# A change to a kernel

A Trainium2 kernel in Tile. Each change is traced through the code before it is run; then its result is given, and at the end why.

## The inputs

From the reference program:

~~~python
D_MODEL = 1024
BATCH = 1
SEQ = 256
DEPTH = 2
PLE_DIM = 256
DIFF_HEADS = 8
DIFF_HEAD_DIM = 64
DIFF_V_DIM = 2 * DIFF_HEAD_DIM
MLA_HEADS = 8
MLA_Q_RANK = 384
MLA_KV_RANK = 256
MLA_NOPE_DIM = 64
MLA_ROPE_DIM = 32
MLA_V_DIM = 64
ROPE_THETA = 10000.0
REL_BUCKETS = 32
REL_MAX_DIST = 128
DENSE_FF = 2816
N_EXPERTS = 8
TOP_K = 2
EXPERT_FF = 3584
EXPERT_BLOCK = 128
Q_BLOCK = 128
EPS = 1e-5
DEEPNORM_ALPHA = (2.0 * DEPTH) ** 0.25
DEEPNORM_BETA = (8.0 * DEPTH) ** -0.25
N_DENSE = (DEPTH + 1) // 2
N_MOE = DEPTH // 2
DIFF_Q_COLS = DIFF_HEADS * 2 * DIFF_HEAD_DIM
DIFF_K_COLS = DIFF_HEADS * 2 * DIFF_HEAD_DIM
DIFF_V_COLS = DIFF_HEADS * DIFF_V_DIM
GATE_COLS = 2 * D_MODEL
IN_SIZES = (DIFF_Q_COLS, DIFF_K_COLS, DIFF_V_COLS, MLA_Q_RANK, MLA_KV_RANK, MLA_ROPE_DIM, GATE_COLS)
IN_SPLIT_IDX = [sum(IN_SIZES[:j + 1]) for j in range(len(IN_SIZES) - 1)]
IN_COLS = sum(IN_SIZES)
kernel_name = "hybrid_diffattn_mla_gated_moe_deepnorm"
~~~

The reference program's inputs, by name, type and shape:

~~~text
x: float32 [1, 256, 1024]
p: float32 [2, 1, 256, 256]
positions: int32 [1, 256]
rel_bias_table: float32 [32, 8]
w_in: float32 [2, 1024, 5792]
b_gate: float32 [2, 2048]
lambda_q1: float32 [2, 64]
lambda_k1: float32 [2, 64]
lambda_q2: float32 [2, 64]
lambda_k2: float32 [2, 64]
diff_subln_g: float32 [2, 128]
mla_q_norm_g: float32 [2, 384]
w_uq: float32 [2, 384, 768]
mla_kv_norm_g: float32 [2, 256]
w_ukv: float32 [2, 256, 1024]
w_branch_diff: float32 [2, 1024, 1024]
w_branch_mla: float32 [2, 512, 1024]
w_out: float32 [2, 1024, 1024]
ln_mix_g: float32 [2, 1024]
ln_mix_b: float32 [2, 1024]
dense_w1: float32 [1, 1024, 2816]
dense_w3: float32 [1, 1024, 2816]
dense_w2: float32 [1, 2816, 1024]
router_w: float32 [1, 1024, 8]
expert_w1: float32 [1, 8, 1024, 3584]
expert_w3: float32 [1, 8, 1024, 3584]
expert_w2: float32 [1, 8, 3584, 1024]
w_ple_gate: float32 [2, 1024, 1024]
w_ple_proj: float32 [2, 256, 1024]
ln_ffn_g: float32 [2, 1024]
ln_ffn_b: float32 [2, 1024]
~~~

## The kernel

This version passes the check below. Parts that the changes do not touch are left out, as marked.

~~~python
import contextlib
import math
import numpy as np
import concourse.bass as bass
import concourse.tile as tile
from concourse import mybir
from concourse.masks import make_identity
F32 = mybir.dt.float32
F32R = mybir.dt.float32r
BF16 = mybir.dt.bfloat16
I32 = mybir.dt.int32
U32 = mybir.dt.uint32
# ... lines 13 to 15 left out
PSUM = bass.MemoryType.PSUM
D = 1024
T = 256
DEPTH = 2
KC = D // 128
H = 8
FF = 2816
NE = 8
EF = 3584
EPS = 1e-5
ALPHA = (2.0 * DEPTH) ** 0.25
NEG = -1e30
MLA_SCALE = 96.0 ** -0.5
MAGIC = 12582912.0
RSQRT_MAGIC = float(0x5F3759DF - (1 << 22) - (1 << 30))
C_DQ, C_DK, C_DV, C_CQ, C_G = 0, 1024, 2048, 3072, 3744
BLK = (slice(0, 128), slice(128, 384))
MM_BUFS = 4
# ... lines 34 to 44 stand in the diff
        m, e = math.frexp(x)
        p = math.ldexp(round(math.ldexp(m, bits)), e - bits)
        out.append(p)
        x -= p
    return out
def shape_consts():
    inv = np.power(10000.0, -(np.arange(16, dtype=np.float64) / 16.0)).astype(np.float32)
    b = np.arange(32)
    big = 2.0 ** 30
    n = np.arange(0, 4096)
    large = 16 + (np.log(np.maximum(n, 1).astype(np.float32) / np.float32(16))
                  / np.float32(math.log(8.0)) * np.float32(16)).astype(np.int32)
    bucket = np.where(n < 16, n, np.minimum(large, 31))
    lo = np.array([np.min(n[bucket == i]) for i in b], np.float64)
    hi = np.array([np.max(n[bucket == i]) for i in b], np.float64)
    lo[0], hi[31] = -big, big
    c = np.zeros((128, 18), np.float32)
    c[:, 0] = np.tile(lo, 4)
    c[:, 1] = np.tile(hi, 4)
    c[:, 2:18] = inv[None, :]
    return c
class Net:
    def __init__(self, tc, ins, consts, out, tap=None):
        self.tc, self.nc, self.i, self.c, self.out = tc, tc.nc, ins, consts, out
        self.rsum = {}
        self.hold, self.first = [], []
        self.ready = []
        self.xp, self.turn, self.width = None, 0, 1024
        self.mh = 3
        self.tap = tap or (lambda name, ap: None)
    def fetch(self, src, a, b):
        if self.xp is not None and self.turn % (RAW_BUFS + XRAW_BUFS) < XRAW_BUFS:
            raw = self.xp.tile([128, 2048], F32, name="raw", tag="xraw", bufs=XRAW_BUFS)
        else:
            raw = self.wp.tile([128, 2048], F32, name="raw", tag="raw", bufs=RAW_BUFS)
        self.turn += 1
        self.nc.sync.dma_start(raw[:, :a * b].rearrange("p (a b) -> p a b", a=a), src)
        return raw
    def parts(self, raw, a, b, lo=None):
        nc = self.nc
        hi = self.wp.tile([128, 2048], F32R, name="whi", tag="whi", bufs=HI_BUFS)
        lo = self.wp.tile([128, 2048], F32R, name="wlo", tag="wlo", bufs=LO_BUFS) if lo is None else lo
        step = max(1, self.width // b) * b
        for c0 in range(0, a * b, step):
            s = slice(c0, min(c0 + step, a * b))
            self.latest = nc.scalar.copy(hi[:, s], raw[:, s])
            with self.after(self.hold.pop() if self.hold else None):
                nc.vector.tensor_tensor(lo[:, s], raw[:, s], hi[:, s], op=OP.subtract)
        return [[t[:, k * b:(k + 1) * b] for k in range(a)] for t in (hi, lo)]
    def stream(self, src, a, b):
        return self.parts(self.fetch(src, a, b), a, b)
    @staticmethod
    def rows(w, k0, nk, c0, ncol):
        return w[k0 * 128:(k0 + nk) * 128, c0:c0 + ncol].rearrange("(k p) n -> p k n", p=128)
    def mm3(self, ps, sh, sl, mh, ml, first, last):
        mm = self.nc.tensor.matmul
        mm(ps, sh, ml, start=first, stop=False)
        mm(ps, sh, mh, start=False, stop=False)
        mm(ps, sl, mh, start=False, stop=last)
    def after(self, i):
        return self.tc.issue_after(i.ins) if i else contextlib.nullcontext()
    def split(self, hi, lo, src):
        self.nc.scalar.copy(hi, src)
        self.nc.vector.tensor_tensor(lo, src, hi, op=OP.subtract)
    def rsqrt(self, y, s, n, d):
# ... lines 110 to 114 left out
        for _ in range(3):
# ... lines 116 to 121 left out
    def start(self):
        nc, cp, i = self.nc, self.cp, self.i
        self.x = cp.tile([128, 2, D], F32, name="x")
        nc.sync.dma_start(self.x[:, 0], i["x"][0, 0:128, :])
        self.ident = cp.tile([128, 128], F32, name="ident")
        make_identity(nc, self.ident)
# ... lines 128 to 135 left out
        self.rw = cp.tile([128, KC, NE], F32, name="rw")
        for r0, nr, nm in ((0, 6, "mla_q_norm_g"), (6, 4, "mla_kv_norm_g"), (10, 2, "diff_subln_g")):
            nc.sync.dma_start(vec[r0:r0 + nr], i[nm].rearrange("l (a p) -> (l a) p", p=128))
    def vectors(self):
        nc, cp, i = self.nc, self.cp, self.i
        pv = self.ap.tile([128, 512], F32, name="pv", tag="at")
        nc.tensor.transpose(pv[:, :12], self.vec, self.ident[:12, :12])
# ... lines 143 to 146 left out
        for c0 in (0, 256):
            nc.gpsimd.affine_select(out=self.mask[:, c0:c0 + 128], in_=self.mask[:, c0:c0 + 128],
                                    pattern=[[-1, 128]], compare_op=OP.is_ge, fill=NEG, base=0,
                                    channel_multiplier=1)
    def lambdas(self):
        nc, cp, i = self.nc, self.cp, self.i
        lam = self.mp.tile([128, 2, 2, 2, 64], F32, name="lam", tag="ed", bufs=2)
        for a, nm in enumerate(("lambda_q1", "lambda_q2", "lambda_k1", "lambda_k2")):
            src = i[nm]
# ... lines 156 to 170 left out
    def rope_tables(self):
        nc, cp, i = self.nc, self.cp, self.i
        with self.tc.tile_pool(name="rope", reuse_waits="tile", bufs=1) as rp:
            cst = self.cst
            pi = rp.tile([128, 2], I32, name="pi")
            nc.sync.dma_start(pi, i["positions"].rearrange("o (t p) -> p (o t)", p=128))
            pf = rp.tile([128, 2], F32, name="pf")
            nc.vector.tensor_copy(pf, pi)
            ang = rp.tile([128, 2, 16], F32, name="ang")
            for tb in range(2):
                nc.vector.tensor_scalar(ang[:, tb], cst[:, 2:18], pf[:, tb:tb + 1], None, op0=OP.mult)
            kk, n0, n1 = (rp.tile([128, 2, 16], F32, name=nm) for nm in ("kk", "n0", "n1"))
# ... lines 183 to 197 left out
            nearest(kk, ang, 1.0 / tau)
            add(ang, kk, -pt[0])
            for n in (1, 2):
                add(ang, n0, p0[n])
                add(ang, n1, p1[n])
                add(ang, kk, -pt[n])
            nearest(kk, ang, 1.0 / tau)
            for n in range(3):
                add(ang, kk, -pt[n])
# ... lines 207 to 209 left out
            nc.vector.scalar_tensor_tensor(kk, ang, -1.0, ang, op0=OP.mult, op1=OP.min)
            nc.vector.tensor_scalar(kk, kk, math.pi / 2.0, None, op0=OP.add)
            nc.scalar.activation(self.cs[:, 0], kk, AF.Sin)
        self.tap("cs", self.cs)
    def bias_start(self):
# ... lines 215 to 222 left out
        parts = self.bparts = []
        for n in range(3):
# ... lines 225 to 229 left out
            parts.append(q)
        ptot = 256 + 64 + 32 + 1
        ih_, fh_ = (bp.tile([128, 768], F32, name=nm, tag="ed", bufs=2) for nm in ("bpi", "bpf"))
# ... lines 233 to 249 left out
    def bias_unit(self, u):
        nc, bp, fl = self.nc, self.mp, self.bpos
        lo, hi = self.cst[:, 0:1], self.cst[:, 1:2]
        qb, ng, k0, g0 = (0, 32, 320, 8 * u) if u < 4 else (1, 64, 256, 8 * (u - 4))
# ... lines 254 to 258 left out
        nc.vector.tensor_scalar(mx, d, lo, hi, op0=OP.max, op1=OP.min)
        nc.vector.tensor_tensor(oh, d, mx, op=OP.is_equal)
        ps = self.ap.tile([128, 512], F32, name="bps", tag="at")
# ... lines 262 to 267 left out
        if u in (3, 11):
            for c0 in ((0,) if u == 3 else (256,)):
                nc.gpsimd.affine_select(out=self.bias[:, :, c0:c0 + 128], in_=self.bias[:, :, c0:c0 + 128],
                                        pattern=[[0, H], [-1, 128]], compare_op=OP.is_ge, fill=NEG, base=0,
                                        channel_multiplier=1)
    def transpose_x(self, tb, cs=(0, 1)):
        nc = self.nc
        for k0 in (4 * c for c in cs):
            ps = self.ap.tile([128, 4, 128], F32, name="xps", tag="at")
            for k in range(4):
                nc.tensor.transpose(ps[:, k, :], self.x[:, tb, (k0 + k) * 128:(k0 + k + 1) * 128], self.ident)
            self.split(self.xh[:, k0:k0 + 4, tb * 128:(tb + 1) * 128],
                       self.xl[:, k0:k0 + 4, tb * 128:(tb + 1) * 128], ps)
    def new_xt(self):
        self.x2 = self.tp.tile([128, KC, 2, T], F32R, name="x2", tag="x2")
        self.xh, self.xl = self.x2[:, :, 0], self.x2[:, :, 1]
    def load_gb(self, nm, l, pool, **kw):
        t = pool.tile([128, 2, D], F32, name="gb", **kw)
        return self.fill_gb(nm, l, t)
    def fill_gb(self, nm, l, t):
        for n, k in enumerate("gb"):
            s = self.i[f"{nm}_{k}"]
            self.nc.gpsimd.dma_start(t[:, n], bass.AP(tensor=s.tensor, offset=s.offset + l * D, ap=[[0, 128], [1, D]]))
        return t[:, 0], t[:, 1]
    def finish_load(self):
        self.last = self.load_gb("ln_ffn", 1, self.mp, tag="g", bufs=2)
    def finish(self):
        g, b = self.last
        self.fu = self.mp.tile([128, 2, D], F32, name="fu", tag="g", bufs=2)
        for tb in range(2):
            self.ln_start(tb, g, self.fu)
        self.ln_root(0, 2)
        for tb in range(2):
# ... lines 301 to 308 left out
        self.nc.vector.scalar_tensor_tensor(xv, xv, f, ps, op0=OP.mult, op1=OP.add,
                                            accum_out=self.rsum[tb][:, c:c + 1])
    def layernorm(self, tb, g, b, u, after):
        self.ln_start(tb, g, u)
        with self.after(self.first[1] if self.first else None):
            self.ln_root(tb)
        for c in range(2):
# ... lines 316 to 318 left out
            after(tb, c)
    def ln_start(self, tb, g, u, tag="mh"):
# ... lines 321 to 323 left out
        nm = sp.tile([128, 1], F32, name="lnm", bufs=2)
# ... lines 325 to 327 left out
        w = self.mp.tile([128, D], BF16, name="lnw", tag=tag, bufs=self.mh if tag == "mh" else 2)
        nc.vector.tensor_scalar(nm, s[:, 0:1], s[:, 1:2], -1.0 / D, op0=OP.add, op1=OP.mult)
        with self.after(self.first[0] if tb and self.first else None):
            nc.scalar.activation(w, r, AF.Square, bias=nm, accum_out=self.lv[:, tb:tb + 1])
        nc.vector.scalar_tensor_tensor(u[:, tb], r, nm, g, op0=OP.add, op1=OP.mult)
    def ln_root(self, tb, n=1):
        self.rsqrt(self.ly[:, tb:tb + n], self.lv[:, tb:tb + n], n, D)
    def ln_scale(self, tb, b, u, c, out=None):
# ... lines 336 to 339 left out
    def xs(self, ps, hv, lv, k0, nk, tb, ntot, lhs):
        s = slice(tb * 128, (tb + 1) * 128)
        for k in range(nk):
            kk = k0 + k
# ... lines 344 to 348 left out
    def wide(self, ps, hv, lv, a, nk, x2):
        mm = self.nc.tensor.matmul
        cs = slice(a * 128, (a + 1) * 128)
        both = ps.rearrange("p a b -> p (a b)")
        for k in range(nk):
            end = k == nk - 1
            hi = (both, hv[k][:, cs], x2[:, k].rearrange("p a b -> p (a b)"))
            lo = (ps[:, 0], lv[k][:, cs], x2[:, k, 0])
            for m, one in enumerate((lo, hi) if end else (hi, lo)):
                mm(*one, start=k == 0 and m == 0, stop=end and m == 1)
    def mixer(self, l):
        nc, i = self.nc, self.i
        w_in = i["w_in"][l]
        mp, sp = self.mp, self.sp
        xt = (self.xh, self.xl)
        first = l == 0
# ... lines 365 to 367 left out
        for c0, n in ((C_CQ, 384), (C_CQ + 384, 288)):
# ... lines 369 to 376 left out
        for j, (c0, n) in enumerate(((0, 384), (384, 288))):
# ... lines 378 to 380 left out
        for tb in range(2):
# ... lines 382 to 386 left out
        for tb in range(2):
# ... lines 388 to 402 left out
        def dqk(n):
            dst, c0, g = ((dq, C_DQ), (dk, C_DK))[n // 4] + (n % 4,)
# ... lines 405 to 440 left out
        for tb in range(2):
# ... lines 442 to 469 left out
        st = self.mla_scores(0, qt, kt)
        for h in range(H):
            e = st
            if h + 1 < H:
                st = self.mla_scores(h + 1, qt, kt)
# ... lines 475 to 483 left out
        def gates(n):
            g, k0 = n // 2, 4 * (n % 2)
            gs = slice(g * 512, (g + 1) * 512)
# ... lines 487 to 502 left out
        st = self.diff_scores(l, 0, dq, dk)
        for h in range(H):
            e, rc = st
            if h + 1 < H:
                st = self.diff_scores(l, h + 1, dq, dk)
# ... lines 508 to 527 left out
        for g in (2, 3, 0, 1):
            gs = slice(g * 512, (g + 1) * 512)
# ... lines 530 to 537 left out
        def branch(c, g, nm, lhs, ks):
            pss = [self.mmp.tile([128, 512], F32, name=nm, tag="mm") for _ in range(2)]
            gs = slice(g * D + c * 512, g * D + (c + 1) * 512)
# ... lines 541 to 570 left out
        raw = self.fetch(self.rows(i["w_out"][l], 4, 4, 512, 512), 4, 512)
        w.append(self.parts(raw, 4, 512, mp.tile([128, 2048], F32R, name="wl", tag="kt")))
# ... lines 573 to 577 left out
        with self.tc.manual_schedule():
            for tb in range(2):
                for c in range(2):
                    self.xs(acc[tb][c], *w[c], 4, 4, tb, KC, (mh, ml))
            if first:
                raw = self.fetch(*self.gate_tile(l, 1))
# ... lines 584 to 595 left out
            if first:
# ... lines 597 to 601 left out
            if first:
                self.gate1 = self.parts(raw, 4, 512)
# ... lines 604 to 623 left out
    def mla_scores(self, h, qt, kt):
        nc, sp = self.nc, self.sp
        s = self.ap.tile([128, 512], F32, name="sm", tag="at")
# ... lines 627 to 631 left out
        for b, r in enumerate(BLK):
# ... lines 633 to 635 left out
        for b, r in enumerate(BLK):
            nc.scalar.activation(e[:, r], e[:, r], AF.Exp, bias=mx[:, b:b + 1], scale=MLA_SCALE, accum_out=sm[:, b:b + 1])
        nc.vector.reciprocal(sm, sm)
        for b, r in enumerate(BLK):
            nc.vector.tensor_scalar(e[:, r], e[:, r], sm[:, b:b + 1], None, op0=OP.mult)
        return e
    def mla_out(self, h, st, vm, oh, ol):
        nc = self.nc
        o = self.ap.tile([128, 2, 128], F32, name="ovp", tag="at")
        v = vm[:, :, h - h % 2:h - h % 2 + 2, :].rearrange("p t a b -> p t (a b)")
        nc.tensor.matmul(o[:, 0, :], v[:, 0], st[:, 0, :], start=True, stop=True)
        nc.tensor.matmul(o[:, 1, :], v[:, 0], st[:, 1, :], start=True, stop=False)
        nc.tensor.matmul(o[:, 1, :], v[:, 1], st[:, 2, :], start=False, stop=True)
        p = slice(64 * (h % 2), 64 * (h % 2) + 64)
        self.split(oh[p, h // 2], ol[p, h // 2], o[p].rearrange("p a b -> p (a b)"))
    def diff_scores(self, l, h, dq, dk):
        nc, mp, sp = self.nc, self.mp, self.sp
# ... lines 653 to 656 left out
        for m in range(2):
            s = self.ap.tile([128, 512], F32, name="sd", tag="at")
# ... lines 659 to 662 left out
            for b, r in enumerate(BLK):
# ... lines 664 to 666 left out
            for b, r in enumerate(BLK):
# ... lines 668 to 672 left out
        for b, r in enumerate(BLK):
            nc.vector.scalar_tensor_tensor(e[:, 0, r], e[:, 1, r], cc[:, b:b + 1], e[:, 0, r], op0=OP.mult, op1=OP.add)
        return e, rc
    def diff_out(self, h, st, rc, v, oa, oss):
        o = self.av(st, v[:, :, h, :], 128, [(oa[:, b, h, :], rc[:, 0, b:b + 1]) for b in range(2)])
        for b in range(2):
            self.nc.scalar.activation(o[:, 2 + b, :], oa[:, b, h, :], AF.Square, accum_out=oss[:, h, b:b + 1])
    def probs_t(self, e):
        nc = self.nc
        pt = self.ap.tile([128, 4, 128], F32, name="ptp", tag="at")
        for j in range(3):
            nc.tensor.transpose(pt[:, j, :], e[:, j * 128:(j + 1) * 128], self.ident)
        st = self.mp.tile([128, 3, 128], F32, name="pts", tag="pts", bufs=2)
        nc.scalar.copy(st, pt[:, 0:3, :])
        return st
    def av(self, st, v, n, dst):
        nc = self.nc
        o = self.ap.tile([128, 4, 128], F32, name="avp", tag="at")
        nc.tensor.matmul(o[:, 0, :n], st[:, 0, :], v[:, 0, :], start=True, stop=True)
        nc.tensor.matmul(o[:, 1, :n], st[:, 1, :], v[:, 0, :], start=True, stop=False)
        nc.tensor.matmul(o[:, 1, :n], st[:, 2, :], v[:, 1, :], start=False, stop=True)
# ... lines 694 to 696 left out
    def ple_load(self, l):
        nc, mp = self.nc, self.mp
        pt = mp.tile([128, 2, 256], F32, name="pt", tag="vm")
        nc.gpsimd.dma_start(pt, self.i["p"][l, 0].rearrange("(t p) c -> p t c", p=128))
        w = self.fetch(self.rows(self.i["w_ple_proj"][l], 0, 2, 0, D), 2, D).rearrange("p (a b) -> p a b", a=2)
        wph, wpl = (mp.tile([128, 2, D], F32R, name=nm, tag=tag) for nm, tag in (("wph", "t1"), ("wpl", "t2")))
        for k in range(2):
            self.split(wph[:, k], wpl[:, k], w[:, k])
        pth, ptl = (mp.tile([128, 2, T], F32R, name=nm, tag="ed", bufs=2) for nm in ("pth", "ptl"))
        ps = self.ap.tile([128, 2, T], F32, name="ptps", tag="at")
        for k in range(2):
            for tb in range(2):
                nc.tensor.transpose(ps[:, k, tb * 128:(tb + 1) * 128], pt[:, tb, k * 128:(k + 1) * 128], self.ident)
        self.split(pth, ptl, ps)
        self.ple = (wph, wpl), (pth, ptl)
    def ple_product(self, tb):
        w, p = self.ple
        for g in range(2):
            ps = self.prs[tb, g] = self.mmp.tile([128, 512], F32, name="prps", tag="mm")
            gs = slice(g * 512, (g + 1) * 512)
            self.xs(ps, [w[0][:, k, gs] for k in range(2)], [w[1][:, k, gs] for k in range(2)], 0, 2, tb, 2, p)
# ... lines 718 to 722 left out
    def gate_add(self, pr, pss, g):
        nc = self.nc
        for tb in range(2):
            gs = slice(g * 512, (g + 1) * 512)
            sg = self.mp.tile([128, 512], F32, name="plsg", tag="mh", bufs=3)
            nc.scalar.activation(sg, pss[tb], AF.Sigmoid)
            nc.vector.tensor_tensor(pr[:, tb, gs], pr[:, tb, gs], sg, op=OP.mult)
            nc.vector.scalar_tensor_tensor(self.x[:, tb, gs], self.x[:, tb, gs], ALPHA, pr[:, tb, gs],
                                           op0=OP.mult, op1=OP.add)
    def gate_ps(self):
        return [self.mmp.tile([128, 512], F32, name="plps", tag="mm") for _ in range(2)]
    def gate_mm(self, pss, w, n, tbs=(0, 1)):
        for tb in tbs:
            self.xs(pss[tb], *w, 4 * (n % 2), 4, tb, KC, (self.xh, self.xl))
    def ple_gate(self, l):
        pr = self.mp.tile([128, 2, D], F32, name="pr")
# ... lines 739 to 753 left out
    def dense(self, j):
        nc, i, mp = self.nc, self.i, self.mp
        w1, w3, w2 = (i[k][j] for k in ("dense_w1", "dense_w3", "dense_w2"))
        blocks = [(c0, min(512, FF - c0)) for c0 in range(0, FF, 512)]
        acc = [[self.ap.tile([128, 512], F32, name="dacc", tag="at") for _ in range(2)] for _ in range(2)]
        def up(w, c0, n):
            pss = [self.mmp.tile([128, 512], F32, name="hps", tag="mm")[:, :n] for _ in range(2)]
            nk = 2048 // n
            for k0 in range(0, KC, nk):
                hv, lv = self.stream(self.rows(w, k0, nk, c0, n), nk, n)
                for tb in range(2):
                    self.xs(pss[tb], hv, lv, k0, nk, tb, KC, (self.xh, self.xl))
            return pss
        def turned(hs, n):
            hh, hl = (mp.tile([128, 4, T], F32R, name=nm, bufs=2) for nm in ("hh", "hl"))
            nq = n // 128
            for tb in range(2):
                ps = self.mmp.tile([128, 4, 128], F32, name="dtp", tag="mm")
                for q in range(nq):
                    nc.tensor.transpose(ps[:, q, :], hs[tb][:, q * 128:(q + 1) * 128], self.ident)
                ts = slice(tb * 128, (tb + 1) * 128)
                self.split(hh[:, :nq, ts], hl[:, :nq, ts], ps[:, :nq])
            return hh, hl
        def down(c0, n, hh, hl, between=None):
            r0 = c0 // 128
            w = [self.stream(self.rows(w2, r0 + q, 2, 0, D), 2, D) for q in range(0, n // 128, 2)]
            for tb in range(2):
                s = slice(tb * 128, (tb + 1) * 128)
                for q in range(n // 128):
                    for c in range(2):
                        cs = slice(c * 512, (c + 1) * 512)
                        hv, lv = w[q // 2]
                        self.mm3(acc[tb][c], hh[:, q, s], hl[:, q, s], hv[q % 2][:, cs], lv[q % 2][:, cs],
                                 r0 + q == 0, r0 + q == FF // 128 - 1)
                if c0 + n == FF:
                    for c in range(2):
                        self.residual(tb, c, acc[tb][c], 1.0)
                elif tb == 0 and between:
                    between()
        prev, last = None, []
        for c0, n in blocks:
            pa = up(w1, c0, n)
            hs = []
            for tb in range(2):
                h = mp.tile([128, 512], F32, name="hf", bufs=4)
                nc.scalar.activation(h[:, :n], pa[tb], AF.Silu)
                hs.append(h)
            t = turned(prev[2], prev[1]) if prev else None
            pb = up(w3, c0, n)
            for tb in range(2):
                nc.vector.tensor_tensor(hs[tb][:, :n], hs[tb][:, :n], pb[tb], op=OP.mult)
            if prev:
                down(prev[0], prev[1], *t, (lambda: last.extend(turned(hs, n))) if c0 + n == FF else None)
            prev = (c0, n, hs)
        down(prev[0], prev[1], *last)
    def norm_and_transpose(self, nm, l):
        u = self.mp.tile([128, 2, D], F32, name="lnu")
        g, b = self.load_gb(nm, l, self.mp, tag="gb")
        self.new_xt()
        for tb in range(2):
            self.layernorm(tb, g, b, u, lambda tb, c: self.transpose_x(tb, (c,)))
        self.first = []
    def route_tables(self):
        nc, rp = self.nc, self.rp
        self.io = rp.tile([128, 128], F32, name="io")
        nc.gpsimd.iota(self.io, pattern=[[1, 128]], base=0, channel_multiplier=0, allow_small_or_imprecise_dtypes=True)
        self.place = rp.tile([128, NP, 2], F32, name="place")
        nc.gpsimd.iota(self.place, pattern=[[1, NP], [NP, 2]], base=0, channel_multiplier=0,
# ... lines 822 to 826 left out
        self.fold = rp.tile([128, 64], F32, name="fold")
        nc.gpsimd.tensor_tensor(self.fold, self.ident[:, 0:64], self.ident[:, 64:128], op=OP.add)
    def before_moe(self, l, xp):
        nc, mp, rp, j = self.nc, self.mp, self.rp, l // 2
        self.hold, self.first = [], []
        self.route_tables()
        raws = [self.fetch(*self.gate_tile(l, n)) for n in range(4)]
        self.xp, self.turn = xp, 0
        his, los = ([self.side(nm, F32R, n, own, extra) for n in range(4)]
                    for nm, own, extra in (("whi", HI_BUFS, XHI_BUFS), ("wlo", LO_BUFS, XLO_BUFS)))
        gws = [[[t[n][:, k * 512:(k + 1) * 512] for k in range(4)] for t in (his, los)] for n in range(4)]
        def high(n):
            nc.scalar.copy(his[n], raws[n])
        def low(n):
            nc.vector.tensor_tensor(los[n], raws[n], his[n], op=OP.subtract)
        rwh, rwl = (mp.tile([128, KC, NE], F32R, name=nm) for nm in ("rwh", "rwl"))
# ... lines 843 to 850 left out
        rps = self.ap.tile([128, 512], F32, name="rps", tag="at")
        for k in range(KC):
            self.mm3(rps[:NE, :T], rwh[:, k], rwl[:, k], self.xh[:, k, :], self.xl[:, k, :], k == 0, k == KC - 1)
        low(1)
        pr = mp.tile([128, 2, D], F32, name="pr")
        self.ple_out(pr, 0)
        pss = [self.gate_ps()]
        self.gate_mm(pss[0], gws[0], 0, (0,))
        m, gg, eq = self.choose(rps)
        self.gate_mm(pss[0], gws[0], 0, (1,))
        self.ple_out(pr, 1)
        nc.scalar.activation(gg[:, :, 1:2], gg[:, :, 1:2], AF.Exp)
        cps = self.counts()
        self.rank(cps)
        high(2)
        high(3)
        self.begin(j)
        self.gate_mm(pss[0], gws[1], 1)
        low(2)
# ... lines 870 to 876 stand in the diff
        self.xtl = rp.tile([128, 2, D], F32R, name="xtl", tag="xtl")
        for tb in range(2):
            self.split(self.xth[:, tb], self.xtl[:, tb], self.x[:, tb])
        self.gate_mm(pss[1], gws[3], 3)
        self.gate_add(pr, pss[0], 0)
        for s in range(2):
            self.cast_hi(s)
            self.cast_lo(s)
        self.gate_add(pr, pss[1], 1)
    def choose(self, rps):
        nc, mp = self.nc, self.mp
        lt = mp.tile([NE, T], F32, name="lt")
        nc.vector.tensor_copy(lt, rps[:NE, :T])
        ps = self.ap.tile([128, 2, 256], F32, name="rtp", tag="at")
        for tb in range(2):
            nc.tensor.transpose(ps[:, tb, :NE], lt[:, tb * 128:(tb + 1) * 128], self.ident[:NE, :NE])
# ... lines 893 to 897 left out
        for tb in range(2):
            nc.vector.max(v8[:, tb], lg[:, tb])
        for tb in range(2):
# ... lines 901 to 905 left out
        nc.vector.tensor_tensor(eq, f8[:, :, 0:2, None].to_broadcast([128, 2, 2, NE]),
                                self.io[:, None, None, :NE].to_broadcast([128, 2, 2, NE]), op=OP.is_equal)
# ... lines 908 to 912 left out
    def counts(self):
        nc, ut, mb = self.nc, self.ut, self.mb
        ps = self.ap.tile([128, 512], F32, name="rkp", tag="at")
# ... lines 916 to 921 left out
    def permute(self, a, b):
# ... lines 923 to 925 left out
        nc.vector.tensor_reduce(self.info[:, a:b], pd[:, a:b], op=OP.add, axis=AX.X)
    def rank(self, ps):
        nc, mp, rp = self.nc, self.mp, self.rp
        st = self.rst = mp.tile([128, 6, NE], F32, name="rst")
        self.pd = mp.tile([128, 6, NE, NE], F32, name="pd")
        self.info = rp.tile([128, 6, NE], F32, name="info")
        self.meta = rp.tile([128, 2 * NE + 1], I32, name="meta")
        key = mp.tile([128, NE], F32, name="key")
        nc.vector.tensor_copy(st[:, 4], self.io[:, :NE])
        nc.vector.scalar_tensor_tensor(key, ps[:, 16:24], float(NE), st[:, 4], op0=OP.mult, op1=OP.subtract)
        nc.vector.tensor_copy(st[:, 5], ps[:, 16:24])
# ... lines 937 to 945 left out
        nc.vector.tensor_copy(self.meta[:, :2 * NE], self.info[:, 4:6].rearrange("p a b -> p (a b)"))
    def places(self, ps, m, gg, eq):
        nc, mp, st = self.nc, self.mp, self.rst
        sl = st[:, 0:2]
# ... lines 950 to 953 left out
        nc.vector.tensor_tensor(gg[:, :, 1:2], gg[:, :, 1:2], gg[:, :, 0:1], op=OP.mult)
        for tb in range(2):
            nc.vector.tensor_scalar(st[:, 2 + tb], eq[:, tb, 0], gg[:, tb, 0:1], None, op0=OP.mult)
            nc.vector.scalar_tensor_tensor(st[:, 2 + tb], eq[:, tb, 1], gg[:, tb, 1:2], st[:, 2 + tb],
                                           op0=OP.mult, op1=OP.add)
        self.permute(0, 4)
        over = mp.tile([128, 2], F32, name="over")
        nc.vector.tensor_scalar(over[:, 0:1], self.info[:, 5, 0:1], -float(LCAP), 0.0, op0=OP.add, op1=OP.max)
        nc.vector.tensor_scalar(over[:, 1:2], self.info[:, 5, 1:2], -float(SCAP), None, op0=OP.add)
        nc.vector.tensor_tensor(over[:, 0:1], over[:, 0:1], over[:, 1:2], op=OP.max)
        nc.vector.tensor_copy(self.meta[:, 2 * NE:], over[:, 0:1])
# ... lines 965 to 982 stand in the diff
                nc.scalar.copy(g[:, k, 1].rearrange("p (a b) -> p a b", a=2), ps[:, :, LCAP:c])
    def two(self, ps, st, mh, ml, first, last):
        mm = self.nc.tensor.matmul
# ... lines 986 to 1000 stand in the diff
        self.jobs = [(q, s, s) for q, s in ORDER] if jobs is None else jobs
        self.blocks, self.steps = self.plan(self.jobs)
        self.raws, self.expert, self.his, self.los = [], {}, [], []
        for _ in range(ahead):
            self.more()
    def more(self):
# ... lines 1007 to 1024 stand in the diff
        return self.wp.tile([128, 2048], dt, name=name, tag=name, bufs=own)
    def halves(self, s):
        n = 2 if s >= len(self.steps) - 2 else 1
# ... lines 1028 to 1127 stand in the diff
                st = turn[bi]["st"]
                order = [(c, k) for k in range(2) for c in range(2)]
# ... lines 1130 to 1136 stand in the diff
                        self.mm3(accs[m]["acc"][c], st[0][:, r // 4, r % 4], st[1][:, r // 4, r % 4], *w, *ends)
            for f in end[s]:
                f()
    def hidden(self):
        return self.mp.tile([128, 512], F32, name="mh", bufs=self.mh)
    def lift(self, ups, hid, bi, mat):
        out = []
        for ps in ups.pop((bi, mat)):
            h = self.hidden()
            self.nc.scalar.copy(h, ps)
            out.append(h)
        hid.setdefault(bi, []).append(out)
    def gated(self, ups, hid, bi):
        hid[bi] = []
        for ps in ups.pop((bi, 0)):
            h = self.hidden()
            self.nc.scalar.activation(h, ps, AF.Silu)
            hid[bi].append(h)
    def product(self, ups, hid, bi):
        for h, ps in zip(hid[bi], ups.pop((bi, 1))):
            self.nc.vector.tensor_tensor(h, h, ps, op=OP.mult)
    def turn_pe(self, hid, turn, bi):
        nc = self.nc
        small = self.jobs[self.blocks[bi][0]][2]
        hs = hid.pop(bi)
# ... lines 1162 to 1173 stand in the diff
    def turn_silu(self, turn, bi):
        turn[bi]["s"] = []
        for ps in turn[bi]["ps"]:
            s = self.mp.tile([128, 4, SCAP], F32, name="fs", bufs=2)
            self.nc.scalar.activation(s, ps[:, 0], AF.Silu)
            turn[bi]["s"].append(s)
    def turn_mult(self, turn, bi):
# ... lines 1181 to 1205 stand in the diff
    def combine(self, accs, m, parts, done):
        nc = self.nc
        q, role, _ = self.jobs[m]
        st, (yh, yl) = accs[m]["st"], accs[m]["y"]
# ... lines 1210 to 1216 stand in the diff
            gate = self.info[:, 2 + tb, 2 * q + role:2 * q + role + 1]
            nc.vector.scalar_tensor_tensor(self.x[:, tb, cs], ps, gate, self.x[:, tb, cs],
                                           op0=OP.mult, op1=OP.add, **kw)
        if done:
            done()
    def moe(self):
        nc, tc, j = self.nc, self.tc, self.j
        with tc.manual_schedule():
            self.run(self.finish)
        over = nc.values_load(self.meta[0:1, 2 * NE:], min_val=0, max_val=T)
        with tc.If(over > 0):
            for r in (0, 1, 2, NP, NP + 1, NP + 2):
                q, role = r % NP, r // NP
                cap = SCAP if role else LCAP
# ... lines 1231 to 1237 stand in the diff
                    self.run(None, False)
                    for tb in range(2):
                        for c in range(2):
                            nc.vector.tensor_reduce(self.rsum[tb][:, c:c + 1], self.x[:, tb, c * 512:(c + 1) * 512],
                                                    op=OP.add, axis=AX.X)
            self.finish_load()
            self.finish()
def body(tc, ins, consts, out, tap=None):
    n = Net(tc, ins, consts, out, tap)
    def pool(name, **kw):
        return tc.tile_pool(name=name, bufs=1, reuse_waits="tile", **kw)
    with pool("const") as cp, pool("small") as sp, pool("weights") as wp, \
            tc.tile_pool(name="mm", bufs=MM_BUFS, space=PSUM) as mmp, tc.tile_pool(name="at", bufs=8 - MM_BUFS, space=PSUM) as ap:
        n.cp, n.sp, n.wp, n.mmp, n.ap = cp, sp, wp, mmp, ap
        with pool("bias") as n.bp, pool("xt") as n.tp:
# ... lines 1253 to 1264 left out
        with pool("route") as n.rp:
            with pool("xraw") as xp:
# ... lines 1267 to 1269 left out
                n.mh = MH_BUFS
# ... lines 1271 to 1274 left out
_INS = ["x", "p", "positions", "rel_bias_table", "w_in", "b_gate", "lambda_q1", "lambda_k1", "lambda_q2", "lambda_k2",
        "diff_subln_g", "mla_q_norm_g", "w_uq", "mla_kv_norm_g", "w_ukv", "w_branch_diff", "w_branch_mla", "w_out",
        "ln_mix_g", "ln_mix_b", "dense_w1", "dense_w3", "dense_w2", "router_w", "expert_w1", "expert_w3", "expert_w2",
        "w_ple_gate", "w_ple_proj", "ln_ffn_g", "ln_ffn_b"]
def kernel(**inputs):
# ... lines 1280 to 1283 left out
    def external(name, a):
        a = np.ascontiguousarray(a)
        arrays[f"in_{name}_dram"] = a
        return nc.dram_tensor(f"in_{name}_dram", a.shape, mybir.dt.from_np(a.dtype), kind="ExternalInput").ap()
# ... lines 1288 to 1290 left out
    out = nc.dram_tensor("out_0_dram", (1, T, D), F32, kind="ExternalOutput").ap()
# ... lines 1292 to 1295 left out
~~~

## The check

Each version is built for the chip and then run in the instruction-level simulator with its race detector on. The run must end, and the outputs must be finite and agree with the reference within bounds. A version can fail by a data race, a semaphore race, a deadlock, NaN or inf, wrong values, a read of memory that it has not written, or a refusal by the build. The simulator fills memory that was never written with NaN and refuses most reads of bytes that still belong to an earlier tile. Tile gives a tile its slot at its first write; tiles of one tag take their slots in the order in which the code first writes them, while other ready work may be reordered; a deadlock over slots is found when the kernel is built. The race detector takes semaphore waits and drains, with what follows from them, as order. Queue order serves between TensorE's matmuls and transposes, except in the row-tile case below; on another engine it does not order a compute instruction's write after an earlier compute instruction's read, whatever the distance. It also counts as data races, when nothing orders them, two engines on one PSUM bank and 32-partition quadrant, reads included; two matmuls from different row tiles of one tiling mode into one bank and quadrant; and two Pool instructions in which different Q7 cores both read or both write the same 16 partitions, the cores being counted from each operand's start partition. A wait on an engine's compute instruction covers its earlier compute instructions. Most reads of SBUF or PSUM bytes last written under another tensor's name are refused, padding included.

## Change 1, to the kernel above

~~~diff
--- before.py
+++ after.py
@@ -34,11 +34,12 @@
 RAW_BUFS = 4
 XRAW_BUFS = 2
 HI_BUFS, XHI_BUFS = 3, 2
-LO_BUFS, XLO_BUFS = 2, 2
-MH_BUFS = 5
+LO_BUFS, XLO_BUFS = 2, 3
+MH_BUFS = 4
+BN = 1024
 LCAP, SCAP = 128, 64
 NP = NE // 2
-ORDER = ((0, 1), (0, 0), (1, 1), (1, 0), (2, 0), (2, 1), (3, 0), (3, 1))
+ORDER = tuple((q, s) for q in range(NP) for s in (0, 1))
 def _pieces(x, bits, n):
     out = []
     for _ in range(n):
@@ -870,7 +871,7 @@
         pss.append(self.gate_ps())
         self.gate_mm(pss[1], gws[2], 2)
         self.places(cps, m, gg, eq)
-        self.sel = rp.tile([128, 2, NP, 256], F32R, name="sel", tag="sel")
+        self.sel = rp.tile([128, 2, 2, 256], F32R, name="sel")
         self.select(0)
         low(3)
         self.xth = rp.tile([128, 2, D], F32R, name="xth")
@@ -965,18 +966,18 @@
     def select(self, q):
         nc = self.nc
         for tb in range(2):
-            nc.vector.tensor_scalar(self.sel[:, tb, q, :LCAP], self.io, self.info[:, tb, 2 * q:2 * q + 1], None,
+            nc.vector.tensor_scalar(self.sel[:, tb, q % 2, :LCAP], self.io, self.info[:, tb, 2 * q:2 * q + 1], None,
                                     op0=OP.is_equal)
-            nc.vector.tensor_scalar(self.sel[:, tb, q, LCAP:].rearrange("p (a b) -> p a b", a=2),
+            nc.vector.tensor_scalar(self.sel[:, tb, q % 2, LCAP:].rearrange("p (a b) -> p a b", a=2),
                                     self.io[:, None, :SCAP].to_broadcast([128, 2, SCAP]),
                                     self.info[:, tb, 2 * q + 1:2 * q + 2], None, op0=OP.is_equal)
-    def gather(self, g, q, ks, c=LCAP + SCAP):
+    def gather(self, g, q, ks, c, pool, tag):
         nc = self.nc
         for k in ks:
-            ps = self.ap.tile([128, 2, 256], F32, name="gps", tag="at")
+            ps = pool.tile([128, 2, 256], F32, name="gps", tag=tag)
             for a, xt in enumerate((self.xth, self.xtl)):
                 for tb in range(2):
-                    nc.tensor.matmul(ps[:, a, :c], xt[:, tb, k * 128:(k + 1) * 128], self.sel[:, tb, q, :c],
+                    nc.tensor.matmul(ps[:, a, :c], xt[:, tb, k * 128:(k + 1) * 128], self.sel[:, tb, q % 2, :c],
                                      start=tb == 0, stop=tb == 1)
             nc.scalar.copy(g[:, k, 0:3:2], ps[:, :, :LCAP])
             if c > LCAP:
@@ -986,15 +987,15 @@
         mm(ps, st, ml, start=first, stop=False)
         mm(ps, st, mh, start=False, stop=last)
     def plan(self, jobs):
-        blocks = [(m, c0, min(1024, EF - c0)) for m in range(len(jobs)) for c0 in range(0, EF, 1024)]
-        steps, prev = [], None
-        for bi, (m, c0, n) in enumerate(blocks):
-            nk = 2048 // n
+        lanes, cuts = min(2, len(jobs)), range(0, EF, BN)
+        blocks = [(m + a, c0, min(BN, EF - c0)) for m in range(0, len(jobs), lanes) for c0 in cuts for a in range(lanes)]
+        steps = []
+        for b0 in range(0, len(blocks) + lanes, lanes):
             for mat in (0, 1):
-                steps += [("up", bi, mat, k0, nk) for k0 in range(0, KC, nk)]
-            if bi:
-                steps += [("down", bi - 1, 0, q, 2) for q in range(0, blocks[bi - 1][2] // 128, 2)]
-        steps += [("down", len(blocks) - 1, 0, q, 2) for q in range(0, blocks[-1][2] // 128, 2)]
+                for b in range(b0, min(b0 + lanes, len(blocks))):
+                    steps += [("up", b, mat, k0) for k0 in range(0, KC, 2048 // blocks[b][2])]
+            for b in range(max(0, b0 - lanes), b0):
+                steps += [("down", b, 0, r) for r in range(0, blocks[b][2] // 128, 2)]
         return blocks, steps
     def begin(self, j, jobs=None, ahead=RAW_BUFS + XRAW_BUFS):
         self.j = j
@@ -1007,18 +1008,18 @@
         t = len(self.raws)
         if t >= len(self.steps):
             return
-        kind, bi, mat, k0, nk = self.steps[t]
+        kind, bi, mat, k0 = self.steps[t]
         m, c0, n = self.blocks[bi]
         if m not in self.expert:
             q, role, _ = self.jobs[m]
             self.expert[m] = self.nc.values_load(self.meta[0:1, 2 * q + role:2 * q + role + 1],
                                                  engines=[mybir.EngineType.SP], min_val=0, max_val=NE - 1)
         if kind == "up":
-            nm, r, c0 = ("expert_w1", "expert_w3")[mat], k0, c0
+            nm, r, nk = ("expert_w1", "expert_w3")[mat], k0, 2048 // n
         else:
-            nm, r, c0, n = "expert_w2", c0 // 128 + k0, 0, D
+            nm, r, nk, c0, n = "expert_w2", c0 // 128 + k0, 2, 0, D
         w = self.i[nm][self.j][bass.ds(self.expert[m], 1), r * 128:(r + nk) * 128, c0:c0 + n]
-        self.raws.append((self.fetch(w.rearrange("o (k p) n -> p (o k) n", p=128), nk, n), nk, n))
+        self.raws.append(self.fetch(w.rearrange("o (k p) n -> p (o k) n", p=128), nk, n))
     def side(self, name, dt, turn, own, extra):
         if turn % (own + extra) < extra:
             return self.xp.tile([128, 2048], dt, name=name, tag="x" + name, bufs=extra)
@@ -1028,100 +1029,112 @@
         return [slice(k * 2048 // n, (k + 1) * 2048 // n) for k in range(n)]
     def cast_hi(self, s):
         if s < len(self.steps):
-            raw, a, b = self.raws[s]
+            raw = self.raws[s]
             hi = self.side("whi", F32R, s, HI_BUFS, XHI_BUFS)
             for p in self.halves(s):
                 self.nc.scalar.copy(hi[:, p], raw[:, p])
             self.his.append(hi)
     def cast_lo(self, s):
         if s < len(self.steps):
-            raw, a, b = self.raws[s]
+            raw = self.raws[s]
             lo = self.side("wlo", F32R, s, LO_BUFS, XLO_BUFS)
             for p in self.halves(s):
                 self.nc.vector.tensor_tensor(lo[:, p], raw[:, p], self.his[s][:, p], op=OP.subtract)
             self.los.append(lo)
     def run(self, done=None, pairs=True):
-        nc, mp, steps, blocks = self.nc, self.mp, self.steps, self.blocks
-        mid, end = ({s: [] for s in range(len(steps) + 8)} for _ in range(2))
+        nc, mp, steps, blocks, jobs = self.nc, self.mp, self.steps, self.blocks, self.jobs
+        total = len(steps)
+        mid, end = ({s: [] for s in range(total + 16)} for _ in range(2))
         first, last = {}, {}
-        for s, (kind, bi, mat, k0, nk) in enumerate(steps):
+        for s, (kind, bi, mat, k0) in enumerate(steps):
             first.setdefault((kind, bi, mat), s)
             last[kind, bi, mat] = s
         gs, ups, hid, accs, turn = {}, {}, {}, {}, {}
+        wide = LCAP + SCAP if pairs else LCAP
         def new_g(q):
             gs[q] = mp.tile([128, KC, 3, 128], F32R, name="g", bufs=2)
-        order = list(dict.fromkeys(q for q, _, _ in self.jobs))
-        wide = LCAP + SCAP if pairs else LCAP
+        lanes = 2 if pairs else 1
+        order = list(dict.fromkeys(q for q, _, _ in jobs))
         new_g(order[0])
-        self.gather(gs[order[0]], order[0], range(KC), wide)
+        self.gather(gs[order[0]], order[0], range(KC), wide, self.ap, "at")
         if done:
-            mid[len(steps) - 16].append(self.finish_load)
-        for a, q in enumerate(order[1:]):
-            m = [x for x, job in enumerate(self.jobs) if job[0] == q][0] - 1
-            bi = [x for x, blk in enumerate(blocks) if blk[0] == m][2]
-            s0 = first["up", bi, 0]
-            mid[s0 - 6].append(lambda q=q: self.select(q))
-            mid[s0].append(lambda q=q: new_g(q))
-            for x in range(4):
-                end[s0 + x].append(lambda q=q, x=x: self.gather(gs[q], q, (2 * x, 2 * x + 1), wide))
+            mid[total - 16].append(self.finish_load)
+        def after(b0):
+            return last["up", b0 + lanes - 1, 1] + 1
+        for q in order[1:]:
+            m = [x for x, job in enumerate(jobs) if job[0] == q][0]
+            b0 = [x for x, blk in enumerate(blocks) if blk[0] == m - 2][2]
+            mid[first["up", b0, 0]].append(lambda q=q: self.select(q))
+            mid[after(b0)].append(lambda q=q: new_g(q))
+            for x, d in enumerate((2, 3, 3, 4, 4, 5, 6, 7)):
+                end[after(b0) + d].append(lambda q=q, x=x: self.gather(gs[q], q, (x,), wide, self.mmp, "mm"))
         for bi, (m, c0, n) in enumerate(blocks):
-            small, nb = self.jobs[m][2], n // 512
+            small = jobs[m][2]
             s1, s3 = last["up", bi, 0], last["up", bi, 1]
-            d0 = first["down", bi, 0]
             if small:
                 for mat, s in ((0, s1), (1, s3)):
                     mid[s + 1].append(lambda bi=bi, mat=mat: self.lift(ups, hid, bi, mat))
+                t = s3 + 2
             else:
                 mid[s1 + 1].append(lambda bi=bi: self.gated(ups, hid, bi))
                 mid[s3 + 1].append(lambda bi=bi: self.product(ups, hid, bi))
-            if bi + 1 < len(blocks):
-                t = last["up", bi + 1, 0]
-                short = blocks[bi + 1][2] == 512
-            else:
-                t, short = first["down", bi - 1, 0], True
+                t = s3 + n // 512 + (1 if n > 512 else 0)
             end[t].append(lambda bi=bi: self.turn_pe(hid, turn, bi))
             if small:
                 mid[t + 1].append(lambda bi=bi: self.turn_silu(turn, bi))
-                mid[t + (1 if short else 2)].append(lambda bi=bi: self.turn_mult(turn, bi))
-                mid[t + (2 if short else 3)].append(lambda bi=bi: self.turn_small(turn, bi))
+                mid[t + 1].append(lambda bi=bi: self.turn_mult(turn, bi))
+                mid[t + 2].append(lambda bi=bi: self.turn_small(turn, bi))
             else:
                 mid[t + 1].append(lambda bi=bi: self.turn_large(turn, bi))
             if c0 + n == EF:
-                d1 = last["down", bi, 0]
-                over = m == len(self.jobs) - 1
-                mid[max(d1 - 3, d0)].append(lambda m=m: self.sel_t(accs, m))
-                x, y, z = (d1, d1, d1) if over else (d1 + 1, d1 + 1, d1 + 2)
-                (end if over else mid)[x].append(lambda m=m: self.acc_split(accs, m))
-                for part in range(1 if over else 4):
-                    end[y if over else y + part].append(
-                        lambda m=m, part=part, over=over: self.combine(accs, m, range(4) if over else (part,), done if over else None))
+                d0, d1 = first["down", bi, 0], last["down", bi, 0]
+                def parts(*at):
+                    for part, s in enumerate(at):
+                        end[s].append(lambda m=m, part=part: self.combine(accs, m, (part,), None))
+                if m == len(jobs) - 1:
+                    end[d0].append(lambda m=m: self.sel_t(accs, m))
+                    end[d1].append(lambda m=m: self.acc_split(accs, m))
+                    end[d1].append(lambda m=m: self.combine(accs, m, range(4), done))
+                elif m == len(jobs) - 2:
+                    end[d0].append(lambda m=m: self.sel_t(accs, m))
+                    mid[d1 + 1].append(lambda m=m: self.acc_split(accs, m))
+                    parts(*[d1 + 1] * 4)
+                else:
+                    z = after(bi + (3 if small else 4))
+                    if small:
+                        end[z + 3].append(lambda m=m: self.sel_t(accs, m))
+                        mid[z + 2].append(lambda m=m: self.acc_split(accs, m))
+                        parts(z + 4, z + 5, z + 6, z + 7)
+                    else:
+                        end[d0].append(lambda m=m: self.sel_t(accs, m))
+                        mid[d1 + 1].append(lambda m=m: self.acc_split(accs, m))
+                        parts(d1 + 2, d1 + 2, z, z + 1)
         ah, al = HI_BUFS + XHI_BUFS - 1, LO_BUFS + XLO_BUFS - 1
-        for s in range(len(self.his), ah):
-            self.cast_hi(s)
-            if s < al:
+        for s in range(max(ah, al)):
+            if len(self.his) <= s < ah:
+                self.cast_hi(s)
+            if len(self.los) <= s < al:
                 self.cast_lo(s)
-        for s, (kind, bi, mat, k0, nk) in enumerate(steps):
+        for s, (kind, bi, mat, k0) in enumerate(steps):
             for f in mid[s]:
                 f()
             self.cast_hi(s + ah)
             self.cast_lo(s + al)
             self.more()
             m, c0, n = blocks[bi]
-            q, role, small = self.jobs[m]
+            q, role, small = jobs[m]
             hi, lo = self.his[s], self.los[s]
             if kind == "up":
                 if k0 == 0:
                     ups[bi, mat] = [self.mmp.tile([128, 512], F32, name="mps", tag="mm") for _ in range(n // 512)]
-                g = gs[q]
-                for k in range(nk):
-                    kk = k0 + k
+                for k in range(2048 // n):
                     for c in range(n // 512):
                         w = [t[:, k * n + c * 512:k * n + (c + 1) * 512] for t in (hi, lo)]
-                        ends = kk == 0, kk == KC - 1
+                        ends = k0 + k == 0, k0 + k == KC - 1
                         if small:
-                            self.two(ups[bi, mat][c], g[:, kk, 1], *w, *ends)
+                            self.two(ups[bi, mat][c], gs[q][:, k0 + k, 1], *w, *ends)
                         else:
-                            self.mm3(ups[bi, mat][c], g[:, kk, 0], g[:, kk, 2], *w, *ends)
+                            self.mm3(ups[bi, mat][c], gs[q][:, k0 + k, 0], gs[q][:, k0 + k, 2], *w, *ends)
             else:
                 if c0 == 0 and k0 == 0:
                     accs[m] = {"acc": [self.ap.tile([128, 512], F32, name="macc", tag="at") for _ in range(2)]}
@@ -1130,7 +1143,7 @@
                 for c, k in (order if len(self.halves(s)) == 2 else sorted(order)):
                     r = k0 + k
                     w = [t[:, k * D + c * 512:k * D + (c + 1) * 512] for t in (hi, lo)]
-                    ends = c0 + r == 0, c0 // 128 + r == EF // 128 - 1
+                    ends = c0 + r == 0, c0 + r * 128 == EF - 128
                     if small:
                         self.two(accs[m]["acc"][c], st[0][:, r // 4, r % 4], *w, *ends)
                     else:
@@ -1162,12 +1175,12 @@
         turn[bi] = {"ps": []}
         for n in range(self.blocks[bi][2] // 512):
             if small:
-                ps = self.ap.tile([128, 2, 4, SCAP], F32, name="ftp", tag="at")
+                ps = self.mmp.tile([128, 2, 4, SCAP], F32, name="ftp", tag="mm")
                 for a in range(2):
                     for q in range(4):
                         nc.tensor.matmul(ps[:, a, q, :], hs[a][n][:, q * 128:(q + 1) * 128], self.fold, start=True, stop=True)
             else:
-                ps = self.ap.tile([128, 4, 128], F32, name="htp", tag="at")
+                ps = self.mmp.tile([128, 4, 128], F32, name="htp", tag="mm")
                 for q in range(4):
                     nc.tensor.transpose(ps[:, q, :], hs[n][:, q * 128:(q + 1) * 128], self.ident)
             turn[bi]["ps"].append(ps)
@@ -1181,25 +1194,25 @@
         for s, ps in zip(turn[bi]["s"], turn[bi]["ps"]):
             self.nc.vector.tensor_tensor(s, s, ps[:, 1], op=OP.mult)
     def turn_small(self, turn, bi):
-        hh = self.mp.tile([128, 2, 4, 128], F32R, name="hi", tag="hi", bufs=2)
+        hh = self.mp.tile([128, 2, 4, 128], F32R, name="sh")
         for n, s in enumerate(turn[bi]["s"]):
             self.split(hh[:, n, :, :SCAP], hh[:, n, :, SCAP:], s)
         turn[bi] = {"st": (hh,)}
     def turn_large(self, turn, bi):
-        hh, hl = (self.mp.tile([128, 2, 4, 128], F32R, name=nm, tag=nm, bufs=2) for nm in ("hi", "lo"))
+        hh, hl = (self.mp.tile([128, 2, 4, 128], F32R, name=nm) for nm in ("hi", "lo"))
         for n, ps in enumerate(turn[bi]["ps"]):
             self.split(hh[:, n], hl[:, n], ps)
         turn[bi] = {"st": (hh, hl)}
     def sel_t(self, accs, m):
         q, _, small = self.jobs[m]
-        st = accs[m]["st"] = self.mp.tile([128, T], F32R, name="selt", bufs=2)
-        ps = self.ap.tile([128, 512], F32, name="stp", tag="at")
+        st = accs[m]["st"] = self.mp.tile([128, T], F32R, name="selt")
+        ps = self.mmp.tile([128, 512], F32, name="stp", tag="mm")
         c0 = LCAP * small
         for tb in range(2):
-            self.nc.tensor.transpose(ps[:, tb * 128:(tb + 1) * 128], self.sel[:, tb, q, c0:c0 + 128].bitcast(F32), self.ident)
+            self.nc.tensor.transpose(ps[:, tb * 128:(tb + 1) * 128], self.sel[:, tb, q % 2, c0:c0 + 128].bitcast(F32), self.ident)
         self.nc.scalar.copy(st, ps[:, :T])
     def acc_split(self, accs, m):
-        yh, yl = (self.mp.tile([128, D], F32R, name=nm, tag=nm, bufs=2) for nm in ("hi", "lo"))
+        yh, yl = (self.mp.tile([128, D], F32R, name=nm) for nm in ("yh", "yl"))
         for c in range(2):
             self.split(yh[:, c * 512:(c + 1) * 512], yl[:, c * 512:(c + 1) * 512], accs[m]["acc"][c])
         accs[m]["y"] = yh, yl
@@ -1210,7 +1223,7 @@
         for part in parts:
             tb, c = part // 2, part % 2
             cs = slice(c * 512, (c + 1) * 512)
-            ps = self.ap.tile([128, 512], F32, name="cbp", tag="at")
+            ps = self.mmp.tile([128, 512], F32, name="cbp", tag="mm")
             nc.tensor.matmul(ps, st[:, tb * 128:(tb + 1) * 128], yh[:, cs], start=True, stop=False)
             nc.tensor.matmul(ps, st[:, tb * 128:(tb + 1) * 128], yl[:, cs], start=False, stop=True)
             kw = {"accum_out": self.rsum[tb][:, c:c + 1]} if done else {}
@@ -1231,7 +1244,7 @@
                 n = nc.values_load(self.meta[0:1, NE + 2 * q + role:NE + 2 * q + role + 1], min_val=0, max_val=T)
                 with tc.If(n > cap):
                     for tb in range(2):
-                        nc.vector.tensor_scalar(self.sel[:, tb, q, :LCAP], self.io, float(cap),
+                        nc.vector.tensor_scalar(self.sel[:, tb, q % 2, :LCAP], self.io, float(cap),
                                                 self.info[:, tb, 2 * q + role:2 * q + role + 1],
                                                 op0=OP.add, op1=OP.is_equal)
                     self.begin(j, [(q, role, 0)])
~~~

### Trace

1. Hunks in order.
 - Constants: `LO_BUFS, XLO_BUFS = 2, 3`, `MH_BUFS = 4`, `BN = 1024`. `ORDER` becomes (0,0),(0,1),(1,0)…, so even jobs are large and odd jobs small.
 - `sel` shrinks to two q entries, and `select`, `gather`, `sel_t` and the overflow path index it with `q % 2`. `gather` takes a pool and tag.
 - `plan`: two jobs run as lanes; steps become 4-tuples.
 - `more`, `cast_hi`, `cast_lo`: `raws` entries become bare tiles.
 - `run`: a new placement of gathers, turns, splits and combines.
 - `turn_pe`, `sel_t`, `combine`: PSUM moves from tag "at" to "mm".
 - `turn_small`: own tag "sh". `turn_large`: "hi" and "lo" lose `bufs=2`. `acc_split`: own tags "yh", "yl". `selt` loses `bufs=2`.

2. Constants and tuples. LO totals 5, so `al` = 4, equal to `ah` = 4. The prologue `max(ah, al)` guards with `len(self.his) <= s < ah` and casts hi before lo at the same s, so `self.his[s]` exists. `before_moe` supplies four his and four los through `begin` and casts two more. Unpacking of `steps` is a 4-tuple at both places, and `nk` is set in both arms of `more`. No bad shape here.

3. Plan by hand. `cuts` = 0, 1024, 2048, 3072, with n = 1024, 1024, 1024, 512. Blocks 0 to 7 belong to jobs 0 and 1 alternately. Group b0 = 0 has no down steps: up(0,0) is steps 0–3, up(1,0) 4–7, up(0,1) 8–11, up(1,1) 12–15. Group b0 = 2: up(2,0) 16–19, up(3,0) 20–23, up(2,1) 24–27, up(3,1) 28–31, down(0) 32–35, down(1) 36–39. So the down steps of a block come one whole group of ups after its own.

4. PSUM "at": does it hold the accumulators? `macc` takes two banks per job, and with two lanes that is all four "at" banks. The initial `gather` uses "at" before any down step; everything else moved to "mm". This closes on `self.gather(..., self.ap, "at")` standing ahead of the step loop.

5. PSUM "mm", four banks, first group. up(0,0) takes two and up(1,0) two. `gated` for block 0 is at mid[4], so up(0,1) at step 8 reuses the first two; `lift` for block 1 at mid[8] frees two for up(1,1) at step 12. `product` for block 0 at mid[12] frees the pair that `turn_pe` at end[14] (t = 11 + 2 + 1) needs. `turn_large` at mid[15] empties them. This fits for these trips.

6. `sel` with two entries: can `select(2)` overwrite entry 0 before job 1's `sel_t`? For q = 2, m = 4, and b0 is the third block of job 2, block 12. `select(2)` is at the first step of up(12,0). Job 1's last block is 7, so z = `after(10)`, just past up(11,1), and `sel_t` is at end[z + 3]. The downs of blocks 8 and 9 (16 steps) follow z, so `sel_t` precedes the select. Closed by `z = after(bi + (3 if small else 4))`.

7. "hi" and "lo" in `turn_large`: the line is now `self.mp.tile([128, 2, 4, 128], F32R, name=nm)` without `bufs`. The creation of `mp` is in left-out lines. The printed helper is `tc.tile_pool(name=name, bufs=1, ...)`, and printed `mp` tiles wanting more than one slot say so (`bufs=2` on "g", "pts", "ed", "hh"). On that, "hi" and "lo" each have one slot. How many block results must live together?
 Block 0: `turn_large(0)` at mid[15] writes the slot. Its readers are the down(0) matmuls, steps 32–35 (`st = turn[bi]["st"]`).
 Block 2: s3 = 27, t = 27 + 2 + 1 = 30, so `turn_large(2)` is at mid[31]. That is before step 32. The second tile is first written while all reads of the first still lie ahead in code order. Two live tiles are asked of one slot.

8. Does this only delay the write, or is there a cycle? `turn_large(2)` begins with `split`: a ScalarE copy into the new hi tile and a VectorE subtract into lo. Both must wait until block 0's tiles are released, after the last matmul of step 35. That step uses `self.his[35]` and `self.los[35]`. With ah = al = 4, `cast_hi(35)` and `cast_lo(35)` are emitted at loop step 31, by `self.cast_hi(s + ah)`, and `for f in mid[s]` runs before them. So on ScalarE the cast for step 35 stands behind the blocked copy; the PSUM page of the Trainium skill states that ScalarE and VectorE queues are strict FIFO. `moe` calls `self.run(self.finish)` under `tc.manual_schedule()`, so the code order should stand. The chain: the copy of `turn_large(2)` waits for step 35 on TensorE; step 35 waits for cast 35; cast 35 is behind that copy. The circle is closed, with no schedule within this order that escapes.

9. Same question for "sh". Block 1: s3 = 15, t = 17, `turn_small(1)` at mid[19]. Block 3: s3 = 31, t = 33, `turn_small(3)` at mid[35]. down(1) is steps 36–39, all later. `cast_hi(39)` is issued at step 35, after mid[35]. Identical cycle, met later than step 8's.

10. Remaining single slots. `yh` and `yl`: job 0's last block is 6 (n = 512), split at mid[d1 + 1] and combined at d1 + 2, z, z + 1; job 1's split is at mid[z + 2]. In code order job 0's last combine, end[z + 1], comes before that write, so one slot serves. `selt`: job 1's `sel_t` at end[z + 3] follows job 0's last combine. These were arranged for one slot; "hi", "lo" and "sh" were not.

11. Overflow path, one lane: up(b,0), up(b,1), then down(b−1) of four steps. For block 1, t = s3 + 3 and `turn_large` is at mid[s3 + 4], before the fourth down step of block 0. The same one-slot conflict repeats there.

12. Other outcomes. Operand legality is unchanged: "mm" tiles are one bank of fp32, read by ScalarE and VectorE, and GpSimd touches none of them. Space: `sel` falls 4 KiB, wlo grows 8 KiB, the `mh` slots fall 2 KiB, hi/lo/sh/yh/yl come to 20 KiB against 16; the total cannot be formed from the printed lines.

13. Weighing. The slot cycle of steps 7 and 8 follows from the printed order at block 2, and would be found at the build as a deadlock over slots. Its one unprinted support is the default slot count of `mp`, which the `pool` helper gives as 1. A space refusal is possible but not shown. The forecast is a deadlock, first at `turn_large(2)` on "hi", with "sh" behind it.

Verdict before the run: it deadlocks (chance of passing: 7 in 100).

### Result

The version deadlocked.

~~~text
DeadlockException: Deadlock detected!
Tile hi_7596 (needed by I-7598, InstTensorCopy from kernel.py::108) is waiting for a slot of tag 'hi' (without tag= or offset=, a tile's tag is its name) of pool 'experts' (bufs=1); all of that tag's slots are held by hi_7273.
Tile ftp_7658 (needed by I-7659, InstMatmult from kernel.py::1181) is waiting for a slot of tag 'mm' of pool 'mm' (bufs=4); all of that tag's slots are held by htp_7586, htp_7591, mps_7548, mps_7549.
Tile raw_7709 (needed by I-7710, InstDMACopy from kernel.py::82) is waiting for a slot of tag 'raw' (without tag= or offset=, a tile's tag is its name) of pool 'weights' (bufs=4); all of that tag's slots are held by raw_7562, raw_7624, raw_7644, raw_7686.
If the tiles on a line above must be live at the same time, raise bufs= for their tag or give some of them another tag.
  line 1305, in kernel: with tile.TileContext(nc) as tc:
~~~

## Trying a fix

Steps 7 and 8 found this: `hi_7596` is block 2's tile, and `hi_7273`, block 0's, holds the one slot until `down(0)`. Step 9's "sh" is the same slip. The "mm" and "raw" lines follow. Splitting after the old downs supplies the order without taking SBUF.

~~~diff
--- before.py
+++ after.py
@@ -1072,4 +1072,5 @@
             small = jobs[m][2]
             s1, s3 = last["up", bi, 0], last["up", bi, 1]
+            free = last.get(("down", bi - lanes, 0), -1) + 1
             if small:
                 for mat, s in ((0, s1), (1, s3)):
@@ -1084,7 +1085,7 @@
                 mid[t + 1].append(lambda bi=bi: self.turn_silu(turn, bi))
                 mid[t + 1].append(lambda bi=bi: self.turn_mult(turn, bi))
-                mid[t + 2].append(lambda bi=bi: self.turn_small(turn, bi))
+                mid[max(t + 2, free)].append(lambda bi=bi: self.turn_small(turn, bi))
             else:
-                mid[t + 1].append(lambda bi=bi: self.turn_large(turn, bi))
+                mid[max(t + 1, free)].append(lambda bi=bi: self.turn_large(turn, bi))
             if c0 + n == EF:
                 d0, d1 = first["down", bi, 0], last["down", bi, 0]
~~~

Blocks 2 and 3 now split at `mid[36]` and `mid[40]`, after the last reads of blocks 0 and 1 and before their own downs; the one-lane path does likewise. The `htp` pair holds two "mm" banks longer, but `lift` at `mid[32]` frees the other two for `combine`, `ftp` and the gathers. The two "fs" tiles also last until the next block pair needs them. No space is added; a space refusal already in the change remains the main risk. Chance of passing: 77 in 100.

The patched version passed the check.

The run confirms that delayed splits let "hi", "lo" and "sh" live in one slot each and that the SBUF total fits; the patched version was not run on a chip. The patch cures the fault. It gives up placing a block's split beside the downs of the block before it in its lane; block 2's split still stands beside `down(1)`. The `lift` at `mid[32]` frees its two banks for block 3's "ftp" only: the first gather of the step loop, at `end[58]`, and the first `combine`, at `end[99]`, belong to later groups and use banks freed there. "last until the next block pair needs them": block 3's "fs" tiles are free after `mid[40]`, before block 5's `turn_silu` at `mid[58]`.

## Why change 1 failed

A wait for a slot is harmless only while everything that frees it can still run without work queued behind the blocked write; this follows from in-order engine queues and the code order under `manual_schedule`. Before the change each block's downs followed the ups of the next block only, every block but the last of a run was split after the downs of the block before it, and `turn_large` and `turn_small` drew on two slots. The change puts a block's split before the end of the downs of the block before it in its lane, and leaves one slot.

On a chip. The build stops while the instructions are being ordered, so no program exists and nothing reaches a chip.

The trace in hindsight. The forecast was right; steps 7 and 8 decided it.

Step 2, "supplies four his and four los through `begin`": `begin` sets `self.his, self.los` to empty lists, and the two casts leave two entries each. Its "at both places" is also a miscount: `steps` is unpacked in three places, once in `more` and twice in `run`, each time as a 4-tuple.

Step 6, "(16 steps)": blocks 8 and 9 take four down steps each, 8 in all; z + 3 still precedes the select.

Step 11, "The same one-slot conflict repeats there": in one lane down(0) is steps 16–19 and the copy is at mid[19], while `cast_hi(19)` went out at step 15, so the wait for the slot repeats but not the cycle (no message shows this path by itself).

Step 7 took the pool's default from the printed `pool` helper, since the line that creates `mp` is left out, and step 8 guessed that code order stands; the message settles the first. Step 9's "sh" cycle was not run by itself: the patched version mends it together with "hi" and "lo".

To carry over. When a change moves a tile's readers later or its writer earlier, or cuts its slots, list for each tag how many tiles are first written before the oldest one's last use. Where that exceeds the slots, check whether that last use needs work that is queued behind the blocked write or depends on it.
